# A change to a kernel

A Trainium2 kernel in Tile for eight cores. Each change is traced through the code before it is run; then its result is given, and at the end why.

## The inputs

From the reference program:

~~~python
D_MODEL = 1024
BATCH = 1
SEQ = 256
DEPTH = 2
MLA_HEADS = 4
MLA_NOPE = 128
MLA_ROPE = 64
MLA_V = 128
MLA_Q_RANK = 384
MLA_KV_RANK = 256
ROPE_THETA = 10000.0
DIFF_HEADS = 4
DIFF_QK = 64
DIFF_V = 2 * DIFF_QK
MIX_WIDTH = MLA_HEADS * MLA_V + DIFF_HEADS * DIFF_V
IN_SIZES = (MLA_Q_RANK, MLA_KV_RANK, MLA_ROPE,
            DIFF_HEADS * 2 * DIFF_QK, DIFF_HEADS * 2 * DIFF_QK, DIFF_HEADS * DIFF_V)
IN_COLS = MLA_Q_RANK + MLA_KV_RANK + MLA_ROPE + 3 * DIFF_HEADS * 2 * DIFF_QK
NUM_BUCKETS = 32
MAX_DISTANCE = 128
D_FF_DENSE = 2816
N_EXPERTS = 8
TOP_K = 2
D_FF_EXPERT = 3584
N_DENSE = (DEPTH + 1) // 2
N_MOE = DEPTH // 2
DN_ALPHA = (2 * DEPTH) ** 0.25
DN_BETA = (8 * DEPTH) ** -0.25
BLOCK_Q = 128
kernel_name = "hybrid_mla_diffattn_deepnorm_moe"
~~~

The reference program's inputs, by name, type and shape, before any split over the cores:

~~~text
x: bfloat16 [1, 256, 1024]
rel_bias: bfloat16 [32, 4]
w_in: bfloat16 [2, 1024, 2240]
mla_q_norm: bfloat16 [2, 384]
mla_kv_norm: bfloat16 [2, 256]
mla_w_uq: bfloat16 [2, 384, 768]
mla_w_uk: bfloat16 [2, 256, 512]
mla_w_uv: bfloat16 [2, 256, 512]
diff_lambda: bfloat16 [2, 4, 64]
diff_norm: bfloat16 [2, 128]
w_o: bfloat16 [2, 1024, 1024]
ln1_g: bfloat16 [2, 1024]
ln1_b: bfloat16 [2, 1024]
ln2_g: bfloat16 [2, 1024]
ln2_b: bfloat16 [2, 1024]
ffn_w_gate: bfloat16 [1, 1024, 2816]
ffn_w_up: bfloat16 [1, 1024, 2816]
ffn_w_down: bfloat16 [1, 2816, 1024]
moe_router: bfloat16 [1, 1024, 8]
moe_w_gate: bfloat16 [1, 8, 1024, 3584]
moe_w_up: bfloat16 [1, 8, 1024, 3584]
moe_w_down: bfloat16 [1, 8, 3584, 1024]
~~~

## The kernel

This version passes the check below. Parts that the changes do not touch are left out, as marked.

~~~python
import math
import ml_dtypes
import numpy as np
import concourse.bass as bass
from concourse import mybir
G8 = [list(range(8))]
F16 = mybir.dt.float16
BF = mybir.dt.bfloat16
F32 = mybir.dt.float32
AF = mybir.ActivationFunctionType
OP = mybir.AluOpType
AX = mybir.AxisListType
SQ2 = 2.0**0.5
NEG = -1.0e30
E = mybir.EngineType
def input_shard_spec():
    ab = ("core_a", "core_b")
    abh = ("core_a", "core_b", "hbm")
    return {
        "rel_bias": (None, ab),
        "mla_w_uq": (None, None, ab),
        "mla_w_uk": (None, None, ab),
# ... lines 23 to 30 left out
def _bits(a):
    a = np.ascontiguousarray(a)
    return a.view(np.uint16).reshape(a.shape[0], -1)
def _consts():
    P = np.arange(128)
# ... lines 36 to 73 left out
    def pack(x):
        cols, at = {}, 0
        for k, v in x.items():
            w = _bits(v).shape[1]
            cols[k] = (at, at + w)
            at += w
        return np.concatenate([_bits(v) for v in x.values()], 1).view(np.int16), cols
    A, ca = pack(a)
    return A, ca, np.stack([x[0] for x in d]), np.stack([x[1] for x in d])
def kernel(tc, ins, outs):
# ... lines 84 to 91 left out
    with st:
        st.enter_context(nc.allow_non_contiguous_dma(reason="small parameters"))
        sb = st.enter_context(tc.sbuf_pool(name="sb", bufs=1))
        tp2 = st.enter_context(tc.sbuf_pool(name="tp2", bufs=2))
        mo = st.enter_context(tc.sbuf_pool(name="mo", bufs=1))
        ps = st.enter_context(tc.psum_pool(name="ps", bufs=8))
        def bank(shape, dt=F32):
            return ps.tile(shape, dt, name="bank")
        st.enter_context(tc.manual_schedule(engines={E.SP, E.Activation, E.PE, E.DVE}))
        U = 7168
        arena = mo.tile([128, 9 * U], BF, name="arena")
        after = [None, None]
        par_v = nc.vector.partition_id() % 2
        def load(dst, src):
            i = nc.sync.dma_start(dst, src)
            if after[0] is not None:
                tc.add_manual_dep(
                    i.ins, after[0].ins.name,
                    mybir.DependencyInfo(mybir.DependencyClass.Sync, mybir.DependencyReason.DATA),
                    reason="load window",
                )
            after[0] = None
            return i
        rb = sb.tile([33, 1], BF, name="rb")
        nc.vector.memset(rb[:], NEG)
        dkz = sb.tile([128, 2, 256], F16, name="dkz")
        nc.vector.memset(dkz[:], 0.0)
        warm_src = sb.tile([128, 512], BF, name="warm_src")
        nc.vector.memset(warm_src[:], 0.0)
        def warm(n, t=None):
            t = bank([128, 512]) if t is None else t
            for _ in range(n):
                nc.tensor.matmul(t[:], warm_src[:, 0:128], warm_src[:], start=True, stop=True)
        def opened(*outs):
            return tc.collective(replica_groups=G8, shared_outs=list(outs), sems=len(outs))
        def send(cc, i, out, in_, then=None, **pattern):
            recv = cc.sems[i]
            inc = cc.remote_dma_broadcast_einops(out, in_, remote_sem=recv, **pattern)
            if then is not None:
                sent = nc.cur_bb.bb.instructions[-1].name
                mark = nc.gpsimd.nop()
                tc.add_manual_dep(
                    mark.ins, sent,
                    mybir.DependencyInfo(mybir.DependencyClass.NoSync, mybir.DependencyReason.DATA), reason="send",
                )
            def wait():
                cc.wait_inc(recv, inc, acquire=[out])
                if then is not None:
                    after[0] = mark
                    then()
            return wait
        def exchange(*args, **pattern):
            send(*args, **pattern)()
        def part(t, at, *shape):
            n = 1
            for d in shape:
                n *= d
            names = "abc"[: len(shape)]
            v = t[:, at : at + n]
            if len(shape) == 1:
                return v
            return v.rearrange(f"p ({' '.join(names)}) -> p {' '.join(names)}", **dict(zip(names, shape)))
        W = {}
        at = 0 * U
# ... lines 156 to 159 left out
        def load_win(l, *names):
            wi = ins["w_in"][l].rearrange("(k p) c -> p k c", p=128)
            for n in names:
                if n == "kv":
                    load(W[n], wi[:, :, 384:704])
                elif n == "cq":
                    load(W[n], wi[:, :, 0:384])
                elif n in ("dq", "dk", "dv"):
                    i = ("dq", "dk", "dv").index(n)
                    load(W[n], wi[:, :, bass.ds(head * 128 + (704 + 512 * i), 128)])
                else:
                    load(W[n], ins["mla_w_" + n][l].rearrange("(k p) c -> p k c", p=128))
        WO = part(arena, 9792, 2, 2, 1024)
        def load_wo(l):
            for i in range(2):
                load(WO[:, l, i], ins["w_o"][l, bass.ds(head * 128 + 512 * i, 128), :])
        F0 = 2 * U
        wg, wu, wd = part(arena, F0, 8, 352), part(arena, F0 + 2816, 8, 352), part(arena, F0 + 5632, 3, 1024)
        UNITS = [(4, 5, 6), (7, 8, 2), (3, 0, 1), (4, 5, 6)]
        def expert(i):
            g, u, d = UNITS[i]
            return part(arena, g * U, 8, 896), part(arena, u * U, 8, 896), part(arena, d * U, 7, 1024)
        def load_expert(i, what):
            for m, h in zip(what[0::2], what[1::2]):
                t = expert(i)["gud".index(m)]
                n = {"g": "gate", "u": "up", "d": "down"}[m]
                src = ins["moe_w_" + n][0, i].rearrange("(k p) c -> p k c", p=128)
                a, b = (0, 512) if h == "0" else (512, 1024 if m == "d" else 896)
                load(t[:, :, a:b], src[:, :, a:b])
        cA = sb.tile([128, blobA.shape[1]], mybir.dt.int16, name="cA")
        cM = sb.tile([128, 256], mybir.dt.int16, name="cM")
        cO = sb.tile([33, 512], mybir.dt.int16, name="cO")
        def const(t, cols, n, dt=BF):
            v = t[:, cols[n][0] : cols[n][1]]
            return v.bitcast(dt)
        nc.gpsimd.dma_start(rb[0:32], ins["rel_bias"][:, :])
        V = sb.tile([12, 128], BF, name="V")
# ... lines 197 to 199 left out
        x_sb = tp2.tile([128, 2, 1024], BF, name="x_sb", tag="x4")
# ... lines 201 to 209 left out
        def load_rest():
            load_win(0, "uk", "uq")
            load(cM[:], dM[bass.ds(par, 1)].rearrange("o p c -> (o p) c"))
            load_win(0, "dv", "uv")
            load_wo(0)
            load(cA[:, e2:], dA[:, e2:])
            for a in range(4):
                load(xo[32 * a : 32 * a + 32], ins["x"][0, bass.ds(pid * 32, 32), 256 * a : 256 * a + 256])
            load_late()
        idb, idf = const(cA, colsA, "idb"), const(cA, colsA, "idf", F16)
        m2, sel, tri = const(cA, colsA, "m2", F16), const(cA, colsA, "sel"), const(cA, colsA, "tri")
        gq, iota = const(cA, colsA, "gq", F32), const(cA, colsA, "iota", F16)
# ... lines 222 to 226 left out
        lamp = tp2.tile([1, 2, 4, 64], BF, name="lamp", tag="Pg", bufs=2)
        nc.gpsimd.dma_start(
            lamp[:].rearrange("p l a d -> p (l a d)"),
            ins["diff_lambda"][:, :, :].rearrange("l a d -> (l a d)").unsqueeze(0),
        )
        xo = tp2.tile([128, 256], BF, name="xo", bufs=1)
        lnR = sb.tile([128, 2, 256], BF, name="lnR")
        LN = ("ln1_g", "ln1_b", "ln2_g", "ln2_b")
        lnQ = {n: sb.tile([128, 2, 256], BF, name="Q" + n) for n in LN}
        for i, n in enumerate(LN):
            nc.gpsimd.dma_start(lnR[32 * i : 32 * i + 4], ins[n][:, :].rearrange("l (q c) -> q l c", q=4))
        rt = sb.tile([128, 8, 8], BF, name="rt")
        def load_late():
            load(wg, ins["ffn_w_gate"][0].rearrange("(k p) c -> p k c", p=128))
            load(wu, ins["ffn_w_up"][0].rearrange("(k p) c -> p k c", p=128))
            load(wd[:, 0:2, :], ins["ffn_w_down"][0, 0:256].rearrange("(k p) c -> p k c", p=128))
            load(wd[0:96, 2, :], ins["ffn_w_down"][0, 256:352])
            load(rt[:], ins["moe_router"][0].rearrange("(k p) e -> p k e", p=128))
        onesb = sb.tile([128, 128], BF, name="onesb")
        nc.vector.memset(onesb[:], 1.0)
        ones32 = sb.tile([1, 128], F32, name="ones32")
        nc.vector.memset(ones32[:], 1.0)
        eps = sb.tile([128, 2], F32, name="eps")
        nc.vector.memset(eps[:, 0:1], 1e-5)
        nc.vector.memset(eps[:, 1:2], 1e-6)
        EPS5, EPS6 = eps[:, 0:1], eps[:, 1:2]
        nc.scalar.preload_act_table_set("natural_log_exp_and_others")
        warm(6)
        xT = tp2.tile([128, 8, 256], BF, name="xT0", tag="x4")
        xTv = xT[:].rearrange("p k (j R r) -> p k j R r", j=2, r=16)
        for T in range(2):
# ... lines 258 to 261 left out
            for jj in range(2):
                (nc.vector.tensor_copy if jj else nc.scalar.copy)(
                    xTv[:, :, jj, 4 * T : 4 * T + 4, :], tv[:, :, jj]
                )
        warm(2)
        vT = sb.tile([128, 12], F32, name="vT")
        gkv32 = vT[:, 0:4].rearrange("p (l c) -> p l c", l=2)
        gqn32 = vT[:, 4:10].rearrange("p (l c) -> p l c", l=2)
        par_t = nc.tensor.partition_id() % 2
        par128, par16 = par_t * 128, par_t * 16
        def rs_from(out, in_, scale, e):
            nc.scalar.activation(out, in_, AF.Ln, bias=e, scale=scale)
            nc.scalar.activation(out, out, AF.Exp, scale=-0.5)
        nlam = sb.tile([128, 2], F32, name="nlam")
        dngT = sb.tile([128, 2], F32, name="dngT")
        res = tp2.tile([128, 256], F32, name="res")
        bnat = sb.tile([128, 2, 256], BF, name="bnat")
        def start_bias():
            pv = bank([1, 512])
            nc.tensor.matmul(pv[:], rb[:], oh, start=True, stop=True)
            v8 = tp2.tile([1, 512], BF, name="v8", tag="Ge", bufs=2)
            nc.vector.tensor_scalar(v8[:], pv[:], 8.0, None, OP.mult)
            row = v8[:]
            for i in range(2):
                spread = bass.AP(row.tensor, row.offset + 128 * i, [list(row.ap[0]), [1, 128 - 16 * i], [1, 256]])
                sent = nc.gpsimd.dma_start(bnat[0 : 128 - 16 * i, i], spread)
            mark = nc.gpsimd.nop()
            tc.add_manual_dep(
                mark.ins, sent.ins.name,
                mybir.DependencyInfo(mybir.DependencyClass.NoSync, mybir.DependencyReason.DATA), reason="sent",
            )
            after[0] = after[1] = mark
            load_rest()
        LAM = [0.8 - 0.6 * math.exp(-0.3 * l) for l in range(2)]
        lsum = sb.tile([1, 2, 2], F32, name="lsum")
        lexp = sb.tile([1, 2, 2], F32, name="lexp")
        def lambda_sums():
            lprod = tp2.tile([1, 2, 2, 64], F32, name="lprod", tag="Pg", bufs=2)
            nc.vector.tensor_tensor(lprod[:], lamp[:, :, 0::2, :], lamp[:, :, 1::2, :], OP.mult)
            nc.vector.tensor_reduce(lsum[:], lprod[:], AX.X, OP.add)
            nc.scalar.activation(lexp[:], lsum[:], AF.Exp)
        def lambda_spread():
            row = sb.tile([1, 2], F32, name="lrow")
            nc.vector.tensor_tensor(row[:], lexp[:, :, 1], lexp[:, :, 0], OP.subtract)
            for l in range(2):
                nc.vector.tensor_scalar(row[:, l : l + 1], row[:, l : l + 1], -LAM[l], None, OP.add)
            pn = bank([128, 2])
            nc.tensor.matmul(pn[:], ones32[:], row[:], start=True, stop=True)
            nc.vector.tensor_copy(nlam[:], pn[:])
        def attention(l, acc_x, W):
            xk, xq, make_xv = acc_x
            kv, cqw = W["kv"], W["cq"]
            s_m, s_d = 192.0**-0.5, 0.125
            wkr = tp2.tile([128, 8, 128], BF, name="wkr", tag="wkr", bufs=1)
            uqr = tp2.tile([128, 3, 128], BF, name="uqr", bufs=1)
            mx = tp2.tile([128, 3], F32, name="mx")
            nb = tp2.tile([128, 3], F32, name="nb")
            sums = tp2.tile([128, 3], F32, name="sums")
            rec = tp2.tile([128, 3], F32, name="rec")
            r1 = tp2.tile([128, 1], F32, name="r1")
            p = tp2.tile([128, 3, 256], F16, name="p", tag="p", bufs=1)
            D = tp2.tile([128, 3, 128], F16, name="D", bufs=1)
            pT = tp2.tile([128, 4, 128], F16, name="pT", bufs=1)
            vv = tp2.tile([128, 2, 2, 128], F16, name="vv", bufs=1)
            oT = tp2.tile([128, 2, 128], F16, name="oT", bufs=1)
            def rotate_kr():
                nc.vector.tensor_copy(wkr[:, :, 0:64], kv[:, :, 256:320])
                nc.vector.tensor_copy(wkr[:, :, 64:96], kv[:, :, 288:320])
                nc.vector.tensor_copy(wkr[:, :, 96:128], kv[:, :, 256:288])
            def rotate_uq():
                nc.vector.tensor_copy(uqr[:, :, 0:64], W["uq"][:, :, 128:192])
                nc.vector.tensor_copy(uqr[:, :, 64:96], W["uq"][:, :, 160:192])
                nc.vector.tensor_copy(uqr[:, :, 96:128], W["uq"][:, :, 128:160])
            def scores_d():
                sd = bank([128, 2, 256])
                sd2 = sd[:].rearrange("p a b -> p (a b)")
                nc.tensor.matmul(sd2, warm_src[:, 0:128], warm_src[:], start=True, stop=False)
                for c in range(2):
                    for i in range(2):
                        nc.tensor.matmul(
                            sd[:, c], sel[0 : 128 - 16 * i, 128 * i : 128 * i + 128],
                            bnat[0 : 128 - 16 * i, i].rearrange("p (R j r) -> p j R r", j=2, r=16),
                            start=False, stop=False,
                        )
                nc.tensor.matmul(sd2, dq[:], dkz[:].rearrange("p a b -> p (a b)"), start=False, stop=True)
                for c in range(2):
                    nc.vector.tensor_reduce(mx[:, 1 + c : 2 + c], sd[:, c], AX.X, OP.max)
                    nc.vector.tensor_scalar(nb[:, 1 + c : 2 + c], mx[:, 1 + c : 2 + c], -s_d, None, OP.mult)
                for c in range(2):
                    nc.scalar.activation(
                        p[:, 1 + c], sd[:, c], AF.Exp, bias=nb[:, 1 + c : 2 + c], scale=s_d,
                        accum_out=sums[:, 1 + c : 2 + c],
                    )
            def factors_d():
                nc.vector.reciprocal(rec[:, 1:3], sums[:, 1:3])
                nc.vector.tensor_tensor(r1[:], rec[:, 2:3], nlam[:, l : l + 1], OP.mult)
                for c, f in ((1, rec[:, 1:2]), (2, r1[:])):
                    nc.vector.tensor_scalar(D[:, c], idf, f, None, OP.mult)
            def turn_d():
                pt = bank([128, 2, 128])
                for t in range(2):
                    for c in (1, 2):
                        nc.tensor.matmul(pt[:, t], p[:, c, 128 * t : 128 * t + 128], D[:, c], start=c == 1, stop=c == 2)
                nc.vector.tensor_copy(pT[:, 2:4], pt[:])
            def values_d(t):
                for k in range(8):
                    nc.tensor.matmul(pdv[:, t], xv(k, t), W["dv"][:, k], start=k == 0, stop=k == 7)
# ... lines 369 to 381 left out
            dq = tp2.tile([128, 128], F16, name="dq", bufs=1)
# ... lines 383 to 387 left out
            ck = tp2.tile([128, 2, 256], F16, name="ck", bufs=1)
            sqk = tp2.tile([128, 2, 256], BF, name="sqk", tag="ap", bufs=1)
            for c in range(2):
                pc = bank([128, 256])
                for k in range(8):
                    nc.tensor.matmul(pc[:], kv[:, k, 128 * c : 128 * c + 128], xk(k), start=k == 0, stop=k == 7)
                if l == 0 and c == 0:
                    pV = bank([128, 12], BF)
                    nc.tensor.transpose(pV[:], V[:], idb[0:12, 0:12])
                    nc.vector.tensor_copy(vT[:], pV[:])
                    for i in range(2):
                        nc.vector.tensor_scalar(dngT[:, i : i + 1], vT[:, 10 + i : 11 + i], 1.0 - LAM[i], None, OP.mult)
                nc.vector.tensor_scalar(ck[:, c], pc[:], gkv32[:, l, c : c + 1], None, OP.mult)
                nc.scalar.activation(sqk[:, c], pc[:], AF.Square, scale=1.0 / 16)
                if l and c == 0:
                    scores_d()
            if l == 0:
# ... lines 405 to 408 left out
            kr1 = tp2.tile([128, 256], F16, name="kr1", bufs=1)
            nc.vector.tensor_tensor(kr1[:], pkr[:], ropec, OP.mult)
            pss = bank([128, 256])
            for c in range(2):
                nc.tensor.matmul(pss[:], onesb[:], sqk[:, c], start=c == 0, stop=c == 1)
            rsk = tp2.tile([128, 256], F32, name="rsk", bufs=1)
            rs_from(rsk[:], pss[:], 1.0, EPS6)
            if l:
                factors_d()
            else:
                scores_d()
            sqq = tp2.tile([128, 3, 128], BF, name="sqq", bufs=1)
            cq = tp2.tile([128, 3, 128], F16, name="cq", bufs=1)
            for c in range(3):
                pq = bank([128, 128])
                for k in range(8):
                    nc.tensor.matmul(pq[:], cqw[:, k, 128 * c : 128 * c + 128], xq(k), start=k == 0, stop=k == 7)
                nc.vector.tensor_scalar(cq[:, c], pq[:], gqn32[:, l, c : c + 1], None, OP.mult)
                nc.scalar.activation(sqq[:, c], pq[:], AF.Square, scale=384.0**-0.5)
            if l == 0:
                lambda_spread()
                factors_d()
                rotate_uq()
            pkr2 = bank([128, 256])
            nc.tensor.matmul(pkr2[:], m2, kr1[:], start=True, stop=True)
            kr = tp2.tile([128, 256], F16, name="kr", bufs=1)
            nc.scalar.copy(kr[:], pkr2[:])
            pcol = bank([128, 3])
            for t in range(2):
                for c in range(2):
                    nc.tensor.matmul(
                        pcol[:, t : t + 1], sqk[:, c, 128 * t : 128 * t + 128], onesb[:, 0:1], start=c == 0, stop=c == 1
                    )
            for c in range(3):
                nc.tensor.matmul(pcol[:, 2:3], sqq[:, c], onesb[:, 0:1], start=c == 0, stop=c == 2)
            rcol = tp2.tile([128, 3], F32, name="rcol", bufs=1)
            rs_from(rcol[:], pcol[:], 1.0, EPS6)
            rss = tp2.tile([128, 1], F32, name="rss")
            pkn = bank([128, 256])
            for c in range(2):
                nc.tensor.matmul(pkn[:], W["uk"][:, c], ck[:, c], start=c == 0, stop=c == 1)
            kn = tp2.tile([128, 256], F16, name="kn", bufs=1)
            nc.vector.tensor_tensor(kn[:], pkn[:], rsk[:], OP.mult)
            pqh = [bank([128, 128]) for _ in range(2)]
            for c in range(3):
                nc.tensor.matmul(pqh[1][:], uqr[:, c], cq[:, c], start=c == 0, stop=c == 2)
            for c in range(3):
                nc.tensor.matmul(pqh[0][:], W["uq"][:, c, 0:128], cq[:, c], start=c == 0, stop=c == 2)
            qn = tp2.tile([128, 2, 128], F16, name="qn", bufs=1)
            nc.vector.tensor_tensor(qn[:, 1], pqh[1][:], ropeq, OP.mult)
            nc.scalar.copy(qn[:, 0], pqh[0][:])
            nc.vector.tensor_scalar(rss[:], rcol[:, 2:3], s_m, None, OP.mult)
            turn_d()
            pdv = bank([128, 2, 128])
            if l:
                values_d(0)
            sm = bank([128, 256])
            nc.tensor.matmul(sm[:], idb, mask, start=True, stop=False)
            nc.tensor.matmul(sm[:], qn[:, 1], kr[:], start=False, stop=False)
            nc.tensor.matmul(sm[:], qn[:, 0], kn[:], start=False, stop=True)
            nc.vector.tensor_reduce(mx[:, 0:1], sm[:], AX.X, OP.max)
            nc.vector.tensor_scalar(nb[:, 0:1], mx[:, 0:1], rss[:], -1.0, OP.mult, OP.mult)
            nc.scalar.activation(p[:, 0], sm[:], AF.Exp, bias=nb[:, 0:1], scale=rss[:], accum_out=sums[:, 0:1])
            if l == 0:
                values_d(0)
            values_d(1)
            nc.vector.tensor_copy(vv[:, :, 1], pdv[:])
            pvm = bank([128, 2, 128])
            for t in range(2):
                for c in range(2):
                    nc.tensor.matmul(pvm[:, t], ck[:, c, 128 * t : 128 * t + 128], W["uv"][:, c], start=c == 0, stop=c == 1)
            po = bank([128, 128])
            for t in range(2):
                nc.tensor.matmul(po[:], vv[:, t, 1], pT[:, 2 + t], start=t == 0, stop=t == 1)
            sqd = tp2.tile([128, 128], BF, name="sqd", bufs=1)
            nc.scalar.activation(sqd[:], po[:], AF.Square, scale=128.0**-0.5)
            for t in range(2):
                nc.scalar.activation(vv[:, t, 0], pvm[:, t], AF.Copy, scale=rcol[:, t : t + 1])
            nc.vector.reciprocal(rec[:, 0:1], sums[:, 0:1])
            nc.vector.tensor_scalar(D[:, 0], idf, rec[:, 0:1], None, OP.mult)
            pd = bank([128, 128])
            nc.tensor.matmul(pd[:], onesb[:], sqd[:], start=True, stop=True)
            pt2 = bank([128, 2, 128])
            for t in range(2):
                nc.tensor.matmul(pt2[:, t], p[:, 0, 128 * t : 128 * t + 128], D[:, 0], start=True, stop=True)
            rsd = tp2.tile([128, 128], F32, name="rsd", bufs=1)
            rs_from(rsd[:], pd[:], 1.0, EPS5)
            nc.vector.tensor_copy(pT[:, 0:2], pt2[:])
            nc.vector.scalar_tensor_tensor(oT[:, 1], po[:], dngT[:, l : l + 1], rsd[:], OP.mult, OP.mult)
            po2 = bank([128, 128])
            for t in range(2):
                nc.tensor.matmul(po2[:], vv[:, t, 0], pT[:, t], start=t == 0, stop=t == 1)
            nc.vector.tensor_copy(oT[:, 0], po2[:])
            if l == 0:
                nc.scalar.activation(res[:], xo[:], AF.Copy, scale=SQ2)
            fa = tp2.tile([128, 1024], F16, name="fa", tag="wkr", bufs=1)
            ym = [bank([128, 512]) for _ in range(2)]
            for i in (1, 0):
                for n in range(2):
                    nc.tensor.matmul(
                        ym[n][:], oT[:, i], WO[:, l, i, 512 * n : 512 * n + 512], start=i == 1, stop=i == 0
                    )
            nc.scalar.copy(fa[:, 0:512], ym[0][:])
            nc.vector.tensor_copy(fa[:, 512:1024], ym[1][:])
            warm(3 if l == 0 else 6)
            return fa
        def out_proj(l, fa, cc, rv, then):
            exchange(cc, 0, rv[:], fa[:], then, rearrange="R (S r) c -> S (R r) c")
            if l == 0:
                for i, n in enumerate(LN):
                    t = bank([128, 512])
                    rows = slice(32 * i, 32 * i + 4)
                    nc.tensor.matmul(t[:], quart[rows], lnR[rows].rearrange("p l c -> p (l c)"), start=True, stop=True)
                    dst = lnQ[n][:].rearrange("p l c -> p (l c)")
                    (nc.vector.tensor_copy if i % 2 else nc.scalar.copy)(dst, t[:])
            y = bank([128, 256])
            for q in range(4):
                nc.tensor.matmul(
                    y[32 * q : 32 * q + 32], bh, rv[:, 256 * q : 256 * q + 256], start=True, stop=True
                )
            return y
        def layer_norm(ps_y, res, gname, l, rows=F16, moe=False):
            y = tp2.tile([128, 256], F32, name="y")
            stt = tp2.tile([128, 2], F32, name="stt")
            nc.vector.scalar_tensor_tensor(y[:], ps_y[:], 1.0, res[:], OP.mult, OP.add, accum_out=stt[:, 0:1])
            sq = tp2.tile([128, 256], F32, name="sq", bufs=1)
            nc.vector.scalar_tensor_tensor(sq[:], y[:], 1.0, y[:], OP.mult, OP.mult, accum_out=stt[:, 1:2])
            if rows == F16:
                warm(4)
            pst = bank([128, 2])
            nc.tensor.matmul(pst[:], gq, stt[:], start=True, stop=True)
            if rows == F16 and not moe:
                warm(5)
            mv = tp2.tile([128, 2], F32, name="mv")
            nc.vector.tensor_copy(mv[:], pst[:])
            m2e = tp2.tile([128, 1], F32, name="m2e")
            nc.vector.tensor_scalar(m2e[:], mv[:, 0:1], mv[:, 0:1], 1e-5, OP.mult, OP.subtract)
            rs = tp2.tile([128, 1], F32, name="rs")
            nc.scalar.activation(rs[:], m2e[:], AF.Ln, bias=mv[:, 1:2], scale=-1.0)
            nc.scalar.activation(rs[:], rs[:], AF.Exp, scale=-0.5)
            g, b = (lnQ[n][:, l, :] for n in gname)
            zq = tp2.tile([128, 256], rows, name="z", bufs=2)
            zf = tp2.tile([128, 256], F32, name="zf", bufs=1)
            nc.vector.scalar_tensor_tensor(zf[:], y[:], mv[:, 0:1], g, OP.subtract, OP.mult)
            nc.vector.scalar_tensor_tensor(zq[:], zf[:], rs[:], b, OP.mult, OP.add)
            if rows == BF:
                return zq, None
            r = tp2.tile([128, 256], F32, name="res")
            nc.scalar.activation(r[:], zq[:], AF.Copy, scale=SQ2)
            return zq, r
        def turn_rows(z, t, zT):
            ptz = t[:, 0:128].bitcast(F16).rearrange("p (h q t) -> p h q t", h=2, q=4)
            for h in range(2):
                nc.tensor.transpose(ptz[:, h].rearrange("p q t -> p (q t)"), z[:, 128 * h : 128 * h + 128], idf)
            nc.vector.tensor_copy(zT[:].rearrange("p (q h) t -> p h q t", h=2), ptz)
        def gather_T(z, cc, xa, then):
            zT = tp2.tile([128, 8, 32], F16, name="zT", bufs=2)
            turn_rows(z, bank([128, 512]), zT)
            warm(8)
            exchange(
                cc, 1, xa[:].rearrange("p R k t -> p R (k t)"), zT[:].rearrange("p k t -> p (k t)"), then,
                repeat="R p c -> S p R c",
            )
        def views(xa):
            def xk(k):
                return xa[:, :, k, :].rearrange("p R (j r) -> p j R r", j=2)
            def xq(k):
                return xa[:, :, k, bass.ds(par16, 16)]
            def make_xv():
                xT = tp2.tile([128, 8, 256], F16, name="xT", tag="yT", bufs=1)
                for j in range(2):
                    nc.vector.tensor_copy(
                        xT[:, :, 128 * j : 128 * j + 128].rearrange("p k (R r) -> p k R r", r=16),
                        xa[:, :, :, 16 * j : 16 * j + 16].rearrange("p R k r -> p k R r"),
                    )
                return lambda k, t: xT[:, k, 128 * t : 128 * t + 128]
            return xk, xq, make_xv
        def reduce_rows(y, rc, halves):
            for jj in range(2):
                for q in range(4):
                    if q // 2 in halves:
                        o = 512 * halves.index(q // 2) + 256 * (q % 2)
                        nc.tensor.matmul(
                            y[32 * q : 32 * q + 32], bs[:, jj], rc[:, jj, o : o + 256], start=jj == 0, stop=jj == 1
                        )
        def sum_half(cc, i, rc, fp, accs, then=None, both=True):
            nc.scalar.copy(fp[:, 0], accs[0][:])
            (nc.vector.tensor_copy if both else nc.scalar.copy)(fp[:, 1], accs[1][:])
            return send(cc, i, rc, fp, then, rearrange="R (S r) j c -> S (R r) j c")
        def new_xa():
            return tp2.tile([128, 8, 8, 32], F16, name="xa", tag="x4")
        hTs = [sb.tile([128, 7, 256], BF, name=f"hTe{i}") for i in range(2)]
        fa = attention(
            0, (lambda k: xT[:, k, :], lambda k: xT[:, k, bass.ds(par128, 128)],
                lambda: lambda k, t: xT[:, k, 128 * t : 128 * t + 128]), W,
        )
        rv = tp2.tile([128, 1024], F16, name="rv", bufs=1)
# ... lines 606 to 612 left out
        hT = tp2.tile([128, 3, 256], F16, name="hT", tag="p", bufs=1)
        for c in range(3):
# ... lines 615 to 619 left out
            sg = tp2.tile([128, 256], F32, name="sg")
            nc.scalar.activation(sg[0:m], pg[0:m, 0], AF.Silu)
            nc.vector.tensor_tensor(hT[0:m, c], sg[0:m], pg[0:m, 1], OP.mult)
        acc = [bank([128, 512]) for _ in range(4)]
        fp = tp2.tile([128, 2, 2, 512], F16, name="fp", tag="t4", bufs=2)
        rc = tp2.tile([128, 2, 2, 512], F16, name="rc", tag="t4", bufs=2)
        xa = new_xa()
        with opened(rc[:, 0], xa[:], rc[:, 1]) as cc:
# ... lines 628 to 644 left out
            gather_T(z, cc, xa, lambda: (load_expert(0, "g0u0d1"), load_expert(1, "d0d1g1")))
        fa = attention(1, views(xa), W)
        yT = tp2.tile([128, 8, 256], BF, name="yT", tag="yT", bufs=1)
        nc.vector.memset(yT[:], 0.0)
        rv = tp2.tile([128, 1024], F16, name="rv", bufs=1)
        za = tp2.tile([128, 2, 1024], F16, name="za_moe", bufs=1)
        ga = tp2.tile([128, 2, 8], F16, name="ga", bufs=1)
        blk = contextlib.ExitStack()
        cc = blk.enter_context(opened(rv[:], za[:], ga[:]))
        y = out_proj(1, fa, cc, rv, lambda: (load_expert(1, "u1"), load_expert(2, "g1")))
        z, res = layer_norm(y, res, ("ln1_g", "ln1_b"), 1, moe=True)
        zr = tp2.tile([32, 1024], F16, name="zr", tag="wkr", bufs=1)
        for q in range(4):
            (nc.vector.tensor_copy if q % 2 else nc.scalar.copy)(zr[:, 256 * q : 256 * q + 256], z[32 * q : 32 * q + 32])
        za_here = send(cc, 1, za[:], zr[:], repeat="R (j r) c -> S (R r) j c", sizes=dict(j=2))
        acc = [bank([128, 512]) for _ in range(4)]
        pb = [bank([128, 512]) for _ in range(4)]
        sgs = [tp2.tile([128, 256], F32, name="sg") for _ in range(2)]
        zT = tp2.tile([128, 8, 32], F16, name="zT", bufs=2)
        turn_rows(z, acc[0], zT)
        pl = acc[1][0:32, 0:8]
        for k in range(8):
            nc.tensor.matmul(pl, zT[:, k], rt[:, k], start=k == 0, stop=k == 7)
        m8 = tp2.tile([32, 8], F32, name="m8", bufs=1)
        nc.vector.max(m8[:], pl)
        n1 = tp2.tile([32, 1], F32, name="n1", bufs=1)
        nc.vector.tensor_scalar(n1[:], m8[:, 0:1], -1.0, None, OP.mult)
        ex = tp2.tile([32, 8], F32, name="ex", bufs=1)
        nc.scalar.activation(ex[:], pl, AF.Exp, bias=n1[:])
        em = tp2.tile([32, 8], F32, name="em", bufs=1)
        ssum = tp2.tile([32, 1], F32, name="ssum", bufs=1)
        nc.vector.scalar_tensor_tensor(em[:], pl, m8[:, 1:2], ex[:], OP.is_ge, OP.mult, accum_out=ssum[:])
        nc.vector.reciprocal(ssum[:], ssum[:])
        gt = tp2.tile([32, 8], F16, name="gt", bufs=1)
        nc.vector.tensor_scalar(gt[:], em[:], ssum[:], None, OP.mult)
        warm(5, acc[3])
        for t in pb:
            warm(1, t)
        warm(2, acc[3])
        ga_here = send(
            cc, 2, ga[:], gt[:], lambda: (load_expert(1, "g0u0"), load_expert(2, "g0u0u1d0d1")),
            repeat="R (j r) c -> S (R r) j c", sizes=dict(j=2),
        )
        za_here()
        ga_here()
        blk.close()
        nc.scalar.preload_act_table(AF.Silu)
        mine = ga[:, :, bass.ds(par_v * 4, 4)]
        mk = tp2.tile([128, 2, 4], BF, name="mk", bufs=1)
        nc.vector.tensor_scalar(mk[:], mine, 0.0, None, OP.is_gt)
        ga32 = tp2.tile([128, 2, 4], F32, name="ga32", bufs=1)
        nc.vector.tensor_copy(ga32[:], mine)
        pcs = acc[2][:, 0:12].rearrange("p (a e) -> p a e", a=3)
        nc.tensor.matmul(pcs[:, 0], tri, mk[:, 0], start=True, stop=True)
        nc.tensor.matmul(pcs[:, 1], onesb[:], mk[:, 0], start=True, stop=False)
        nc.tensor.matmul(pcs[:, 1], tri, mk[:, 1], start=False, stop=True)
        nc.tensor.matmul(pcs[:, 2], onesb[:], mk[:, 0], start=True, stop=False)
        nc.tensor.matmul(pcs[:, 2], onesb[:], mk[:, 1], start=False, stop=True)
        cnt = tp2.tile([1, 13], mybir.dt.int32, name="cnt", bufs=1)
        for i, v in enumerate((1, 2, 4, 128, 256)):
            nc.gpsimd.memset(cnt[:, 8 + i : 9 + i], v)
        nc.vector.tensor_scalar(cnt[:, 0:4], pcs[0:1, 2], 1.0, None, OP.max)
        big = tp2.tile([1, 4], F32, name="big", bufs=1)
        nc.vector.tensor_scalar(big[:], pcs[0:1, 2], 128.5, 127.0, OP.is_gt, OP.mult)
        nc.vector.tensor_scalar(cnt[:, 4:8], big[:], 1.0, None, OP.add)
        warm(3, acc[3])
        slot = tp2.tile([128, 2, 4], F32, name="slot", bufs=1)
        nc.vector.tensor_tensor(slot[:], pcs[:, 0:2], mk[:], OP.mult)
        Pes, Pgs, xgs, yes = {}, {}, {}, {}
        def select(e):
            Pe = Pes[e] = tp2.tile([128, 2, 256], BF, name="Pe")
            for jj in range(2):
                (nc.gpsimd if e else nc.vector).tensor_scalar(Pe[:, jj], iota, slot[:, jj, e : e + 1], None, OP.is_equal)
        select(0)
        _, counts = nc.values_load_multi_w_load_instructions(
            cnt[0:1], engines=[E.PE, E.DVE, E.Activation], min_val=1, max_val=256,
            skip_runtime_bounds_check_because="counts of 256 tokens, at least 1",
        )
        pbi = [0]
        def nxt():
            t = pb[pbi[0] % 4]
            pbi[0] += 1
            return t
        def set_shapes(eng, e):
            n_e, w_e = counts[e], counts[4 + e]
            a, b, c = (eng.shape_register(3 * e + i) for i in range(3))
            one, two, four, step, two_step = counts[8:]
            flat = (one, one)
            split = [(one, w_e), (step, four), flat, flat]
            if eng is nc.tensor:
                shapes = [[(one, n_e), flat, flat, flat], split, [(one, w_e), flat, flat, flat]]
            else:
                shapes = [[(one, n_e), (two_step, two), flat, flat], split]
            eng.move_shape([a, b, c][: len(shapes)], shapes)
        def fit(ap, eng, e, wide=0):
            return ap.shape_from_register(eng.shape_register(3 * e + wide))
        def select_gates(e):
            Pg = Pgs[e] = tp2.tile([128, 2, 256], F16, name="Pg", tag="Pg", bufs=2)
            for jj in range(2):
                (nc.gpsimd if e else nc.vector).tensor_scalar(
                    Pg[:, jj], iota, slot[:, jj, e : e + 1], ga32[:, jj, e : e + 1], OP.is_equal, OP.mult
                )
        def gather(e, part):
            Pe = Pes[e]
            if part[0] == 0:
                xgs[e] = tp2.tile([128, 8, 256], BF, name="xg", tag="x4")
            xg = xgs[e]
            for k2 in part:
                t = nxt()
                for kk in range(2):
                    k = 2 * k2 + kk
                    for jj in range(2):
                        nc.tensor.matmul(
                            fit(t[:, 256 * kk : 256 * kk + 256], nc.tensor, e), za[:, jj, 128 * k : 128 * k + 128],
                            fit(Pe[:, jj], nc.tensor, e), start=jj == 0, stop=jj == 1,
                        )
                copy2(xg[:, 2 * k2 : 2 * k2 + 2], t[:].rearrange("p (a b) -> p a b", a=2), e, 0, k2 % 2)
        def gate_up(e, c):
            eg, eu, _ = expert(e)
            xg, hT = xgs[e], hTs[e % 2]
            t = nxt()
            o = 128 * c
            for i, w in enumerate((eg, eu)):
                for k in range(8):
                    nc.tensor.matmul(
                        fit(t[:, 256 * i : 256 * i + 256], nc.tensor, e), w[:, k, o : o + 128], fit(xg[:, k], nc.tensor, e),
                        start=k == 0, stop=k == 7,
                    )
            sg = sgs[c % 2]
            nc.scalar.activation(sg[:], t[:, 0:256], AF.Silu)
            nc.vector.tensor_tensor(hT[:, c], sg[:], t[:, 256:512], OP.mult)
        Ges = {}
        def gate_columns(e):
            Pg = Pgs[e]
            tg = nxt()
            tgv = tg[:, 0:256].bitcast(F16).rearrange("p (s j t) -> p s j t", s=2, j=2)
            for s_ in range(2):
                for jj in range(2):
                    nc.tensor.transpose(tgv[:, s_, jj], Pg[:, jj, 128 * s_ : 128 * s_ + 128], idf)
            Ge = Ges[e] = tp2.tile([128, 2, 2, 128], F16, name="Ge", tag="Ge", bufs=2)
            nc.scalar.copy(Ge[:].rearrange("p a b c -> p (a b c)"), tg[:, 0:256].bitcast(F16))
# ... lines 786 to 798 left out
        def copy2(dst, src, e, which, on_dve):
            eng = nc.vector if on_dve else nc.scalar
            if which is not None:
                dst, src = fit(dst, eng, e, which), fit(src, eng, e, which)
            if on_dve:
                nc.vector.tensor_copy(dst, src)
            else:
                nc.scalar.activation(dst, src, AF.Copy)
        def turn(e, part, cols=(0, 1), split=False):
            if e not in yes:
                yes[e] = tp2.tile([128, 2, 2, 512], BF, name="ye", tag="t4", bufs=2)
            ye = yes[e]
            for s_ in part:
                for n in cols:
                    ts = [nxt(), nxt()] if split and not s_ else [nxt()]
                    w = 4 // len(ts)
                    for kk in range(4):
                        o, r_ = ts[kk // w][:, 128 * kk : 128 * kk + 128], idb
                        if s_:
                            o, r_ = fit(o, nc.tensor, e, 2), fit(r_, nc.tensor, e, 2)
                        nc.tensor.matmul(o, yT[:, 4 * n + kk, 128 * s_ : 128 * s_ + 128], r_, start=True, stop=True)
                    for i, t in enumerate(ts):
                        c = slice(128 * w * i, 128 * w * i + 128 * w)
                        copy2(
                            ye[:, s_, n, c].rearrange("p (a b) -> p a b", b=128),
                            t[:, c].rearrange("p (a b) -> p a b", b=128),
                            e, 1 if s_ else None, i if len(ts) > 1 else n,
                        )
        def scatter(e, cols=(0, 1)):
            Ge, ye = Ges[e], yes[e]
            for i in range(4):
                jj, n = i // 2, i % 2
                if n not in cols:
                    continue
                for s_ in range(2):
                    o, r_ = acc[i][:], ye[:, s_, n]
                    if s_:
                        o, r_ = (fit(v.rearrange("p (a b) -> p a b", a=4), nc.tensor, e, 1) for v in (o, r_))
                    nc.tensor.matmul(o, Ge[:, s_, jj], r_, start=(e == 0 and s_ == 0), stop=(e == 3 and s_ == 1))
        shaped = (nc.tensor, nc.vector, nc.scalar)
        if True:
            for eng in shaped:
                set_shapes(eng, 0)
            gather(0, (0, 1, 2, 3))
            select_gates(0)
            for e in range(4):
                gate_up(e, 0)
                gate_up(e, 1)
                if e < 3:
                    select(e + 1)
                    select_gates(e + 1)
                    for eng in shaped:
                        set_shapes(eng, e + 1)
                gate_up(e, 2)
                if e:
# ... lines 854 to 873 left out
        with opened(rcs[0], rcs[1], zo[0:64], zo[64:128]) as cc:
            fp = tp2.tile([128, 2, 2, 512], F16, name="fp", tag="t4", bufs=2)
# ... lines 876 to 900 left out
~~~

## The check

Each version is built for the chip and then run in the instruction-level simulator with its race detector on. The run must end, and the outputs must be finite and agree with the reference within bounds. A version can fail by a data race, a semaphore race, a deadlock, NaN or inf, wrong values, a read of memory that it has not written, or a refusal by the build. The simulator fills memory that was never written with NaN and refuses most reads of bytes that still belong to an earlier tile. Tile gives a tile its slot at its first write; tiles of one tag take their slots in the order in which the code first writes them, while other ready work may be reordered; a deadlock over slots is found when the kernel is built. The race detector takes semaphore waits and drains, with what follows from them, as order. Queue order serves between TensorE's matmuls and transposes, except in the row-tile case below; on another engine it does not order a compute instruction's write after an earlier compute instruction's read, whatever the distance. It also counts as data races, when nothing orders them, two engines on one PSUM bank and 32-partition quadrant, reads included; two matmuls from different row tiles of one tiling mode into one bank and quadrant; and two Pool instructions in which different Q7 cores both read or both write the same 16 partitions, the cores being counted from each operand's start partition. A wait on an engine's compute instruction covers its earlier compute instructions. Most reads of SBUF or PSUM bytes last written under another tensor's name are refused, padding included.

## Change 1, to the kernel above

~~~diff
--- before.py
+++ after.py
@@ -244,6 +244,8 @@
             load(rt[:], ins["moe_router"][0].rearrange("(k p) e -> p k e", p=128))
         onesb = sb.tile([128, 128], BF, name="onesb")
         nc.vector.memset(onesb[:], 1.0)
+        onesf = sb.tile([128, 128], F16, name="onesf")
+        nc.vector.memset(onesf[:], 1.0)
         ones32 = sb.tile([1, 128], F32, name="ones32")
         nc.vector.memset(ones32[:], 1.0)
         eps = sb.tile([128, 2], F32, name="eps")
@@ -300,11 +302,12 @@
             nc.vector.tensor_tensor(lprod[:], lamp[:, :, 0::2, :], lamp[:, :, 1::2, :], OP.mult)
             nc.vector.tensor_reduce(lsum[:], lprod[:], AX.X, OP.add)
             nc.scalar.activation(lexp[:], lsum[:], AF.Exp)
-        def lambda_spread():
-            row = sb.tile([1, 2], F32, name="lrow")
+        row = sb.tile([1, 2], F32, name="lrow")
+        def lambda_row():
             nc.vector.tensor_tensor(row[:], lexp[:, :, 1], lexp[:, :, 0], OP.subtract)
             for l in range(2):
                 nc.vector.tensor_scalar(row[:, l : l + 1], row[:, l : l + 1], -LAM[l], None, OP.add)
+        def lambda_spread():
             pn = bank([128, 2])
             nc.tensor.matmul(pn[:], ones32[:], row[:], start=True, stop=True)
             nc.vector.tensor_copy(nlam[:], pn[:])
@@ -329,9 +332,10 @@
                 nc.vector.tensor_copy(wkr[:, :, 64:96], kv[:, :, 288:320])
                 nc.vector.tensor_copy(wkr[:, :, 96:128], kv[:, :, 256:288])
             def rotate_uq():
-                nc.vector.tensor_copy(uqr[:, :, 0:64], W["uq"][:, :, 128:192])
-                nc.vector.tensor_copy(uqr[:, :, 64:96], W["uq"][:, :, 160:192])
-                nc.vector.tensor_copy(uqr[:, :, 96:128], W["uq"][:, :, 128:160])
+                eng = nc.vector if l else nc.gpsimd
+                eng.tensor_copy(uqr[:, :, 0:64], W["uq"][:, :, 128:192])
+                eng.tensor_copy(uqr[:, :, 64:96], W["uq"][:, :, 160:192])
+                eng.tensor_copy(uqr[:, :, 96:128], W["uq"][:, :, 128:160])
             def scores_d():
                 sd = bank([128, 2, 256])
                 sd2 = sd[:].rearrange("p a b -> p (a b)")
@@ -425,10 +429,12 @@
                     nc.tensor.matmul(pq[:], cqw[:, k, 128 * c : 128 * c + 128], xq(k), start=k == 0, stop=k == 7)
                 nc.vector.tensor_scalar(cq[:, c], pq[:], gqn32[:, l, c : c + 1], None, OP.mult)
                 nc.scalar.activation(sqq[:, c], pq[:], AF.Square, scale=384.0**-0.5)
+                if l == 0 and c < 2:
+                    (lambda_row, lambda_spread)[c]()
             if l == 0:
-                lambda_spread()
+                rotate_uq()
+            if l == 0:
                 factors_d()
-                rotate_uq()
             pkr2 = bank([128, 256])
             nc.tensor.matmul(pkr2[:], m2, kr1[:], start=True, stop=True)
             kr = tp2.tile([128, 256], F16, name="kr", bufs=1)
@@ -468,7 +474,7 @@
             nc.tensor.matmul(sm[:], qn[:, 0], kn[:], start=False, stop=True)
             nc.vector.tensor_reduce(mx[:, 0:1], sm[:], AX.X, OP.max)
             nc.vector.tensor_scalar(nb[:, 0:1], mx[:, 0:1], rss[:], -1.0, OP.mult, OP.mult)
-            nc.scalar.activation(p[:, 0], sm[:], AF.Exp, bias=nb[:, 0:1], scale=rss[:], accum_out=sums[:, 0:1])
+            nc.scalar.activation(p[:, 0], sm[:], AF.Exp, bias=nb[:, 0:1], scale=rss[:])
             if l == 0:
                 values_d(0)
             values_d(1)
@@ -481,35 +487,38 @@
             for t in range(2):
                 nc.tensor.matmul(po[:], vv[:, t, 1], pT[:, 2 + t], start=t == 0, stop=t == 1)
             sqd = tp2.tile([128, 128], BF, name="sqd", bufs=1)
-            nc.scalar.activation(sqd[:], po[:], AF.Square, scale=128.0**-0.5)
+            nc.vector.scalar_tensor_tensor(sqd[:], po[:], 1.0 / 128, po[:], OP.mult, OP.mult)
+            pd = bank([128, 128])
+            nc.tensor.matmul(pd[:], onesb[:], sqd[:], start=True, stop=True)
+            rsd = tp2.tile([128, 128], F32, name="rsd", bufs=1)
+            rs_from(rsd[:], pd[:], 1.0, EPS5)
             for t in range(2):
                 nc.scalar.activation(vv[:, t, 0], pvm[:, t], AF.Copy, scale=rcol[:, t : t + 1])
-            nc.vector.reciprocal(rec[:, 0:1], sums[:, 0:1])
-            nc.vector.tensor_scalar(D[:, 0], idf, rec[:, 0:1], None, OP.mult)
-            pd = bank([128, 128])
-            nc.tensor.matmul(pd[:], onesb[:], sqd[:], start=True, stop=True)
             pt2 = bank([128, 2, 128])
             for t in range(2):
-                nc.tensor.matmul(pt2[:, t], p[:, 0, 128 * t : 128 * t + 128], D[:, 0], start=True, stop=True)
-            rsd = tp2.tile([128, 128], F32, name="rsd", bufs=1)
-            rs_from(rsd[:], pd[:], 1.0, EPS5)
+                nc.tensor.matmul(pt2[:, t], p[:, 0, 128 * t : 128 * t + 128], idf, start=True, stop=True)
+            nc.vector.scalar_tensor_tensor(oT[:, 1], po[:], dngT[:, l : l + 1], rsd[:], OP.mult, OP.mult)
             nc.vector.tensor_copy(pT[:, 0:2], pt2[:])
-            nc.vector.scalar_tensor_tensor(oT[:, 1], po[:], dngT[:, l : l + 1], rsd[:], OP.mult, OP.mult)
+            pm = bank([128, 128])
             po2 = bank([128, 128])
             for t in range(2):
+                nc.tensor.matmul(pm[:], onesf[:], pT[:, t], start=t == 0, stop=t == 1)
+            rm = tp2.tile([128, 128], F32, name="rm", bufs=1)
+            nc.vector.reciprocal(rm[:], pm[:])
+            for t in range(2):
                 nc.tensor.matmul(po2[:], vv[:, t, 0], pT[:, t], start=t == 0, stop=t == 1)
-            nc.vector.tensor_copy(oT[:, 0], po2[:])
+            nc.vector.tensor_tensor(oT[:, 0], po2[:], rm[:], OP.mult)
             if l == 0:
                 nc.scalar.activation(res[:], xo[:], AF.Copy, scale=SQ2)
             fa = tp2.tile([128, 1024], F16, name="fa", tag="wkr", bufs=1)
-            ym = [bank([128, 512]) for _ in range(2)]
+            ym = [bank([128, 256]) for _ in range(4)]
             for i in (1, 0):
-                for n in range(2):
+                for n in range(4):
                     nc.tensor.matmul(
-                        ym[n][:], oT[:, i], WO[:, l, i, 512 * n : 512 * n + 512], start=i == 1, stop=i == 0
+                        ym[n][:], oT[:, i], WO[:, l, i, 256 * n : 256 * n + 256], start=i == 1, stop=i == 0
                     )
-            nc.scalar.copy(fa[:, 0:512], ym[0][:])
-            nc.vector.tensor_copy(fa[:, 512:1024], ym[1][:])
+            for n in range(4):
+                (nc.vector.tensor_copy if n % 2 else nc.scalar.copy)(fa[:, 256 * n : 256 * n + 256], ym[n][:])
             warm(3 if l == 0 else 6)
             return fa
         def out_proj(l, fa, cc, rv, then):
@@ -539,6 +548,8 @@
             nc.tensor.matmul(pst[:], gq, stt[:], start=True, stop=True)
             if rows == F16 and not moe:
                 warm(5)
+            if moe:
+                warm(3)
             mv = tp2.tile([128, 2], F32, name="mv")
             nc.vector.tensor_copy(mv[:], pst[:])
             m2e = tp2.tile([128, 1], F32, name="m2e")
@@ -677,10 +688,8 @@
         nc.vector.reciprocal(ssum[:], ssum[:])
         gt = tp2.tile([32, 8], F16, name="gt", bufs=1)
         nc.vector.tensor_scalar(gt[:], em[:], ssum[:], None, OP.mult)
-        warm(5, acc[3])
         for t in pb:
             warm(1, t)
-        warm(2, acc[3])
         ga_here = send(
             cc, 2, ga[:], gt[:], lambda: (load_expert(1, "g0u0"), load_expert(2, "g0u0u1d0d1")),
             repeat="R (j r) c -> S (R r) j c", sizes=dict(j=2),
@@ -689,6 +698,16 @@
         ga_here()
         blk.close()
         nc.scalar.preload_act_table(AF.Silu)
+        cnt = tp2.tile([1, 4, 2], mybir.dt.int32, name="cnt", bufs=1)
+        fixed = tp2.tile([1, 5], mybir.dt.int32, name="fixed", bufs=1)
+        for i, v in enumerate((1, 2, 4, 128, 256)):
+            nc.gpsimd.memset(fixed[:, i : i + 1], v)
+        def registers(row):
+            return nc.values_load_multi_w_load_instructions(
+                row, engines=[E.PE, E.DVE, E.Activation], min_val=1, max_val=256,
+                skip_runtime_bounds_check_because="counts of 256 tokens, at least 1",
+            )[1]
+        one, two, four, step, two_step = registers(fixed[:])
         mine = ga[:, :, bass.ds(par_v * 4, 4)]
         mk = tp2.tile([128, 2, 4], BF, name="mk", bufs=1)
         nc.vector.tensor_scalar(mk[:], mine, 0.0, None, OP.is_gt)
@@ -700,13 +719,10 @@
         nc.tensor.matmul(pcs[:, 1], tri, mk[:, 1], start=False, stop=True)
         nc.tensor.matmul(pcs[:, 2], onesb[:], mk[:, 0], start=True, stop=False)
         nc.tensor.matmul(pcs[:, 2], onesb[:], mk[:, 1], start=False, stop=True)
-        cnt = tp2.tile([1, 13], mybir.dt.int32, name="cnt", bufs=1)
-        for i, v in enumerate((1, 2, 4, 128, 256)):
-            nc.gpsimd.memset(cnt[:, 8 + i : 9 + i], v)
-        nc.vector.tensor_scalar(cnt[:, 0:4], pcs[0:1, 2], 1.0, None, OP.max)
+        nc.vector.tensor_scalar(cnt[:, :, 0], pcs[0:1, 2], 1.0, None, OP.max)
         big = tp2.tile([1, 4], F32, name="big", bufs=1)
         nc.vector.tensor_scalar(big[:], pcs[0:1, 2], 128.5, 127.0, OP.is_gt, OP.mult)
-        nc.vector.tensor_scalar(cnt[:, 4:8], big[:], 1.0, None, OP.add)
+        nc.vector.tensor_scalar(cnt[:, :, 1], big[:], 1.0, None, OP.add)
         warm(3, acc[3])
         slot = tp2.tile([128, 2, 4], F32, name="slot", bufs=1)
         nc.vector.tensor_tensor(slot[:], pcs[:, 0:2], mk[:], OP.mult)
@@ -716,19 +732,14 @@
             for jj in range(2):
                 (nc.gpsimd if e else nc.vector).tensor_scalar(Pe[:, jj], iota, slot[:, jj, e : e + 1], None, OP.is_equal)
         select(0)
-        _, counts = nc.values_load_multi_w_load_instructions(
-            cnt[0:1], engines=[E.PE, E.DVE, E.Activation], min_val=1, max_val=256,
-            skip_runtime_bounds_check_because="counts of 256 tokens, at least 1",
-        )
         pbi = [0]
         def nxt():
             t = pb[pbi[0] % 4]
             pbi[0] += 1
             return t
         def set_shapes(eng, e):
-            n_e, w_e = counts[e], counts[4 + e]
+            n_e, w_e = counts[e]
             a, b, c = (eng.shape_register(3 * e + i) for i in range(3))
-            one, two, four, step, two_step = counts[8:]
             flat = (one, one)
             split = [(one, w_e), (step, four), flat, flat]
             if eng is nc.tensor:
@@ -837,9 +848,13 @@
                     nc.tensor.matmul(o, Ge[:, s_, jj], r_, start=(e == 0 and s_ == 0), stop=(e == 3 and s_ == 1))
         shaped = (nc.tensor, nc.vector, nc.scalar)
         if True:
+            counts = {0: registers(cnt[:, 0])}
             for eng in shaped:
                 set_shapes(eng, 0)
             gather(0, (0, 1, 2, 3))
+            rest = registers(cnt[:, 1:4].rearrange("p e c -> p (e c)"))
+            for e in range(1, 4):
+                counts[e] = (rest[2 * e - 2], rest[2 * e - 1])
             select_gates(0)
             for e in range(4):
                 gate_up(e, 0)
~~~

### Trace

1. Hunks in order.
 - `onesf`: F16 [128,128], DVE memset.
 - `row` moves to kernel scope; `lambda_row` is split from `lambda_spread`.
 - `rotate_uq`: Pool for l=0, DVE for l=1.
 - cq loop: lambda calls at c=0 and c=1; rotate precedes `factors_d`.
 - The `p[:, 0]` exponential loses `accum_out`.
 - Tail of attention: `sqd` moves from ScalarE to VectorE; `pd`/`rsd` move up; `pt2` uses `idf`; new PSUM `pm` and SBUF `rm`; `ym` becomes four [128,256] tiles.
 - `layer_norm`: `warm(3)` when moe. Two warms on `acc[3]` are removed.
 - `cnt` becomes [1,4,2]; `fixed` [1,5] is new; three register loads replace one.

2. `onesf`: who writes it? `nc.vector.memset(onesf[:], 1.0)` fills all 128 columns under that name before attention. Its only read is stationary in `pm`, F16 against F16 `pT`. The new SBUF tiles take 256 B here, 512 B for `rm`, plus the small padded `fixed`.

3. Lambda split: does `lambda_row` read `lexp` too early? `lambda_sums` writes it; its call is in left-out lines. At c=0 the three row operations write both columns of `row`; at c=1 `nc.tensor.matmul(pn[:], ones32[:], row[:]...)` reads them, then `nlam` is copied. `factors_d` reads `nlam` after the loop, so the printed order holds. `start_bias` has its own local `row`.

4. `rotate_uq` on Pool: operands `uqr` and `W["uq"]` are SBUF, so no PSUM rule is touched. The writes cover columns 0:64, 64:96 and 96:128, the whole tile. All operands start at partition 0, so Q7 core k always has partitions 16k to 16k+15, and no core reads what another wrote. The uq load depends on an earlier Pool `mark`; the copies depend on the load. That chain runs forward only. The l=1 call is in left-out lines.

5. Softmax algebra: without `accum_out`, is anything reading `sums[:, 0:1]`? The old `rec[:, 0:1]` and `D[:, 0]` lines are gone; `factors_d` reads only 1:3. `pt2[:, t]` is p transposed, giving `pT[token, query]`. `pm` is ones transposed times `pT`, summed over t=0,1: the row sum of each query on every partition. `rm` is its reciprocal, and `oT[:, 0] = po2 * rm` normalises column by column. The row maximum gives exp(0)=1, so the sum is at least about 1 and the reciprocal is finite. Both DVE operations have one PSUM tensor each.

6. The new `sqd`: `nc.vector.scalar_tensor_tensor(sqd[:], po[:], 1.0 / 128, po[:], OP.mult, OP.mult)`. The first tensor input is `po[:]`, the scalar is an immediate, the second tensor input is again `po[:]`. Where is `po`? `po = bank([128, 128])`, from `ps`, the PSUM pool. Is this legal for VectorE? The Trainium skill's PSUM page says that a VectorE instruction may take at most one tensor input from PSUM, and that with two the second reads as zeros with no error reported. Its exceptions are pointer scalars and the match-value pairs; neither describes `scalar_tensor_tensor`. That both inputs name the same tile is not listed as an exception.

7. Does other code show the form? `layer_norm` squares `y[:]` by `y[:]`, but that `y` is `tp2.tile`, SBUF. Its first operation pairs `ps_y` with SBUF `res`. `hT` pairs SBUF `sg` with PSUM. `oT[:, 1]` pairs `po` with SBUF `rsd`, and `dngT` is a pointer scalar. The old square was a ScalarE activation with one input. So this is the only printed DVE operation with two PSUM tensor inputs, reached at l=0 on every core.

8. What follows? If the builder applies the operand rule, the build stops here. If nothing checks and the second input is zero, `sqd` is 0, `pd` is 0, and `rsd` is (1e-5)^-0.5, about 316, so `oT[:, 1]` is finite and far off. If the simulator reads both faithfully, the value is po²/128, just what ScalarE computed.

9. Order at the tail: ScalarE waits for `pd`, PE for `sqd`, DVE for `po`; the `vv` copies follow `rsd` on ScalarE and feed only `po2`. No arrow returns. Banks near the peak: `po`, `pd`, `pvm`, `pt2`, `pm`, `po2`, six. Then four `ym` are first written at i=1; the older ones are freed by DVE and ScalarE work that precedes any `ym` read. `po2` and `pm` with four `ym` make six, one warm tile seven, within eight.

10. `ym`: n=0..3 takes `WO` columns 256n to 256n+256; the copies fill `fa` 0:256 up to 768:1024. Each tile has its own bank, so one group's start does not clear another's bits.

11. Removed warms: bank first writes become acc0, acc1, pb0 to pb3, acc2 (`pcs`), acc3 (`warm(3, acc[3])`): eight tiles, earlier ones already consumed.

12. Registers: `fixed` columns 0..4 get 1, 2, 4, 128, 256, all inside 1..256. `cnt[:, :, 0]` and `cnt[:, :, 1]` are [1,4], matching `pcs[0:1, 2]` and `big`. e=0 loads two values; `rest` has six: e=1 takes 0,1, e=2 takes 2,3, e=3 takes 4,5. The total stays 13 per engine, and `counts[1]` exists before the first `set_shapes(eng, 1)`. Whether left-out `down` indexes `counts` is unseen.

13. Weighing: the lambda split, Pool copies, softmax, banks and registers close on printed lines. The `sqd` operation breaks a stated VectorE operand rule on every schedule. A refusal by the build would be met first; wrong values come next if it goes unchecked, and a pass remains possible if neither builder nor simulator applies the rule. The forecast is a build refusal at `sqd`.

Verdict before the run: the build refuses it (chance of passing: 27 in 100).

### Result

The version was refused by the build.

~~~text
AssertionError: scalar_tensor_tensor: in0 and in1 cannot both be in PSUM; an instruction reads at most one non-scalar input from PSUM (copy one to SBUF first)
~~~

## Trying a fix

Step 6 found it: the message's `in0` and `in1` are both `po[:]`, from `bank`, in the new `sqd` line. One input must lie in SBUF. Staging `po` in `rsd` keeps the square on VectorE and adds no tile; `rs_from` overwrites `rsd` later.

~~~diff
--- before.py
+++ after.py
@@ -488,8 +488,9 @@
                 nc.tensor.matmul(po[:], vv[:, t, 1], pT[:, 2 + t], start=t == 0, stop=t == 1)
             sqd = tp2.tile([128, 128], BF, name="sqd", bufs=1)
-            nc.vector.scalar_tensor_tensor(sqd[:], po[:], 1.0 / 128, po[:], OP.mult, OP.mult)
+            rsd = tp2.tile([128, 128], F32, name="rsd", bufs=1)
+            nc.vector.tensor_copy(rsd[:], po[:])
+            nc.vector.scalar_tensor_tensor(sqd[:], rsd[:], 1.0 / 128, rsd[:], OP.mult, OP.mult)
             pd = bank([128, 128])
             nc.tensor.matmul(pd[:], onesb[:], sqd[:], start=True, stop=True)
-            rsd = tp2.tile([128, 128], F32, name="rsd", bufs=1)
             rs_from(rsd[:], pd[:], 1.0, EPS5)
             for t in range(2):
~~~

The square now reads only SBUF, and the copy reads one PSUM tensor. Both values are F32, so `sqd` is po²/128 as before. `rs_from` rewrites `rsd` only after `pd`, which depends on the square; the old value is not needed then. No bank or SBUF bytes are added. What remains is a fault that the refusal hid, in the `ym` banks, the register loads or left-out users of `counts`. A pass is likely. Chance of passing: 77 in 100.

The patched version passed the check.

The pass confirms that one PSUM input too many at `sqd` was the fault, and that the printed hunks build and run together; none was tested alone. The patched version was not run on a chip. The patch cures the fault for the check and keeps the square on VectorE. It gives up a direct read of `po` for one more VectorE copy. Rewriting `rsd` adds no order that `pd` did not already impose. No other printed place shows the slip.

## Why change 1 failed

The deciding rule is that a VectorE instruction takes at most one tensor input from PSUM. The Trainium skill's PSUM page states it, and the builder asserts it before any schedule or data matters. Reading one tile twice is no exemption.

The passing kernel squared `po[:]` with `nc.scalar.activation(sqd[:], po[:], AF.Square, scale=128.0**-0.5)`. That has one tensor input, which protected the line until the square became a product.

On a chip. The build refuses this version, so no program exists and nothing reaches a chip.

The trace in hindsight. The forecast was right. Step 6 decided it by tracing `po` to the PSUM pool; step 7's contrast with the SBUF square in `layer_norm` holds on recount.

The result settles step 8's doubt: the builder applies the rule. Steps 3, 4 and 12 leaned in part on left-out lines. The trace named no second fault, and the patched version, with every other part of the change in place, passed.

To carry over. When an elementwise step moves from ScalarE to VectorE and a square becomes a product of two tensor inputs, trace each non-scalar input to its pool: at most one may lie in PSUM, even when both are the same tile.
